# A change to a kernel

A Trainium2 kernel in Tile. Each change is traced through the code before it is run; then its result is given, and at the end why.

## The inputs

From the reference program:

~~~python
D_MODEL = 1024
BATCH = 1
SEQ = 1024
DEPTH = 1
CHUNK = 64
Q_BLOCK = 128
ROPE_THETA = 10000.0
EPS = 1e-6
GN_EPS = 1e-5
NEG_BIG = -1e30
A_HEADS = 8
A_HEAD_DIM = 64
IDX_HEADS = 8
IDX_DIM = 64
TOPK_MAX = 256
A_WIDTH = A_HEADS * A_HEAD_DIM
R_HEADS = 4
R_QK_DIM = 128
R_V_DIM = 256
R_WIDTH = R_HEADS * R_V_DIM
D_FF = 2816
PLE_DIM = 256
IN_SPLITS = (
    A_HEADS * A_HEAD_DIM,
    A_HEAD_DIM,
    A_HEAD_DIM,
    IDX_HEADS * IDX_DIM,
    IDX_DIM,
    IDX_HEADS,
    R_HEADS * R_QK_DIM,
    R_HEADS * R_QK_DIM,
    R_HEADS * R_V_DIM,
    R_HEADS * R_V_DIM,
    D_MODEL,
    D_MODEL,
)
IN_WIDTH = sum(IN_SPLITS)
kernel_name = 'hybrid_dsa_retention_macaron'
_drawn_inputs = setup_inputs
def setup_inputs(seed: int = 0) -> dict:
    key = jax.random.key(seed)
    ks = jax.random.split(key, 24)
    f32 = jnp.float32
    def w(k, shape, fan_in, scale=1.0):
        return jax.random.normal(k, shape, f32) * (scale * fan_in ** -0.5)
    def gain(k, shape):
        return 1.0 + 0.05 * jax.random.normal(k, shape, f32)
    offsets = jax.random.randint(ks[2], (BATCH, 1), 0, 4096)
    positions = (offsets + jnp.arange(SEQ)[None, :]).astype(jnp.int32)
    return {
        'x': jax.random.normal(ks[0], (BATCH, SEQ, D_MODEL), f32),
        'p': jax.random.normal(ks[1], (DEPTH, BATCH, SEQ, PLE_DIM), f32),
        'positions': positions,
        'ffn1_norm': gain(ks[3], (DEPTH, D_MODEL)),
        'ffn1_w_gate': w(ks[4], (DEPTH, D_MODEL, D_FF), D_MODEL),
        'ffn1_w_up': w(ks[5], (DEPTH, D_MODEL, D_FF), D_MODEL),
        'ffn1_w_down': w(ks[6], (DEPTH, D_FF, D_MODEL), D_FF, 0.5),
        'mix_norm': gain(ks[7], (DEPTH, D_MODEL)),
        'w_in': w(ks[8], (DEPTH, D_MODEL, IN_WIDTH), D_MODEL),
        'ret_gn': gain(ks[9], (DEPTH, R_WIDTH)),
        'w_branch_a': w(ks[10], (DEPTH, A_WIDTH, D_MODEL), A_WIDTH),
        'w_branch_b': w(ks[11], (DEPTH, R_WIDTH, D_MODEL), R_WIDTH),
        'w_out': w(ks[12], (DEPTH, D_MODEL, D_MODEL), D_MODEL, 0.5),
        'ffn2_norm': gain(ks[13], (DEPTH, D_MODEL)),
        'ffn2_w_gate': w(ks[14], (DEPTH, D_MODEL, D_FF), D_MODEL),
        'ffn2_w_up': w(ks[15], (DEPTH, D_MODEL, D_FF), D_MODEL),
        'ffn2_w_down': w(ks[16], (DEPTH, D_FF, D_MODEL), D_FF, 0.5),
        'ple_norm': gain(ks[17], (DEPTH, D_MODEL)),
        'w_ple_gate': w(ks[18], (DEPTH, D_MODEL, D_MODEL), D_MODEL),
        'w_ple_proj': w(ks[19], (DEPTH, PLE_DIM, D_MODEL), PLE_DIM, 0.5),
        'final_norm': gain(ks[20], (D_MODEL,)),
    }
def setup_inputs(seed=0):
    import zlib
    import numpy as np
    out = dict(_drawn_inputs(seed))
    spreads = {}
    factors = {'ffn1_norm': 5.371,
     'mix_norm': 3.309,
     'ret_gn': 7.422,
     'ffn2_norm': 5.402,
     'ple_norm': 8.0}
    for name, (base, spread) in spreads.items():
        noise = np.random.default_rng([zlib.crc32(name.encode()), seed]).standard_normal(out[name].shape)
        drawn = base * np.exp(spread * noise) if base else spread * noise
        out[name] = __import__('jax').numpy.asarray(drawn.astype(out[name].dtype))
    for name, factor in factors.items():
        out[name] = (out[name] * factor).astype(out[name].dtype)
    return out
~~~

## The kernel

This version passes the check below. Parts that the changes do not touch are left out, as marked.

~~~python
from contextlib import ExitStack
import numpy as np
import concourse.bass as bass
import concourse.tile as tile
from concourse import mybir
from concourse._compat import with_exitstack
from concourse.masks import make_identity
F32 = mybir.dt.float32
F32R = mybir.dt.float32r
BF = mybir.dt.bfloat16
I32 = mybir.dt.int32
U32 = mybir.dt.uint32
AF = mybir.ActivationFunctionType
OP = mybir.AluOpType
PSUM = bass.MemoryType.PSUM
DRAM = bass.MemoryType.DRAM
P = 128
S = 1024
D = 1024
NB = S // P
KT = D // P
FF = 2816
NF = FF // P
EPS = 1e-6
GN_EPS = 1e-5
NEG = -1e30
GUARD = 0.5 * NEG
TOPK = 256
RH = 4
TWO_PI = 2.0 * np.pi
MAGIC = 1.5 * 2.0**23
W_PAIRS = 6
W_RAW = 2
N_BEFORE = 8
N_RET = [2, 2, 2, 2]
IDX_FILL = [0, 0, 0, 8, 8, 8, 16, 16]
IDX_TURN = [0.2, 0.45, 0.7]
QR_BUFS = 1
DRAIN = 4
RET_FILL = [0] + [4] * 32 + [0, 8, 8]
MERGE_FILL = 24
RET_STAGES = [(6, 4, 'store'), (5, 2, 'cross'), (0, 3, 'values'), (6, 1, 'turn'), (3, 2, 'inner'), (4, 2, 'state')]
ATT_TURN = [3, 6]
def _consts():
    g = 1.0 - 2.0 ** (-5.0 - np.arange(RH, dtype=np.float64))
    j = np.arange(P)
    dist = np.abs(j[:, None] - j[None, :])
    seen = (j[:, None] // 64) <= (j[None, :] // 64)
    dm = np.stack([np.where(seen, gg ** dist, 0.0) * P**-0.5 for gg in g], 1)
    dq = np.stack([gg ** (j + 1.0) for gg in g], 1)
    dk = np.stack([gg ** (127.0 - j) * P**-0.5 for gg in g], 1)
    inv = np.concatenate([10000.0 ** (-np.arange(h, dtype=np.float64) / h) for h in (32, 64)])
    inv = np.broadcast_to(inv[None], (P, 96))
    cst = np.concatenate([dm.reshape(P, RH * P), dq, dk, inv], 1).astype(np.float32)
    bits = np.broadcast_to((1 << np.arange(30, -1, -1)).astype(np.int32)[None], (P, 31))
    return np.ascontiguousarray(cst), np.ascontiguousarray(bits)
C_DM, C_DQ, C_DK, C_INV = 0, 512, 516, 520
GAMMA_BLK = [float((1.0 - 2.0 ** (-5.0 - h)) ** 128) for h in range(RH)]
def _two_pi_parts():
    c1 = np.floor(TWO_PI * 2**9) / 2**9
    c2 = np.floor((TWO_PI - c1) * 2**21) / 2**21
    c3 = TWO_PI - c1 - c2
    return float(c1), float(c2), float(np.float32(c3))
class Weights:
    def __init__(self, nc, pool, jobs):
        self.nc, self.jobs = nc, jobs
        self.raw_free = [pool.tile([P, 1024], F32, name=f"wraw{i}") for i in range(W_RAW)]
        self.free = [(pool.tile([P, 1024], F32R, name=f"wh{i}"), pool.tile([P, 1024], F32R, name=f"wl{i}"))
                     for i in range(W_PAIRS)]
        self.raw, self.pair = [], {}
        self.rows = {j[0]: j[1] for j in jobs}
        self.loaded = 0
    def load(self):
        key, k, c, side, pieces = self.jobs[self.loaded]
        t = self.raw_free.pop(0)
        v = t[:, : k * c].rearrange("p (k c) -> p k c", k=k)
        for c0, c1, ap in pieces:
            self.nc.sync.dma_start(v[:, :, c0:c1], ap)
        self.raw.append((key, k, c, side, t))
        self.loaded += 1
    def pump(self):
        while True:
            while self.loaded < len(self.jobs) and self.raw_free:
                self.load()
            if not self.raw or not self.free:
                return
            key, k, c, side, t = self.raw.pop(0)
            h, l = slot = self.free.pop(0)
            n = k * c
            self.nc.scalar.activation(h[:, :n], t[:, :n], AF.Copy)
            eng = self.nc.gpsimd if side else self.nc.vector
            eng.tensor_tensor(l[:, :n], t[:, :n], h[:, :n].bitcast(F32), op=OP.subtract)
            self.raw_free.append(t)
            self.pair[key] = slot, tuple(x[:, :n].rearrange("p (k c) -> p k c", k=k) for x in slot)
    def __getitem__(self, key):
        return self.pair[key][1]
    def release(self, key):
        self.free.append(self.pair.pop(key)[0])
        self.pump()
def weave(*lists):
    items = []
    for a, l in enumerate(lists):
        for i, f in enumerate(l):
            items.append(((i + 0.5) / len(l), a, i, f))
    for _, _, _, f in sorted(items, key=lambda t: t[:3]):
        f()
@with_exitstack
def hybrid_block_kernel(
    ctx: ExitStack, tc: tile.TileContext,
    x, p, positions, ffn1_norm, ffn1_w_gate, ffn1_w_up, ffn1_w_down,
    mix_norm, w_in, ret_gn, w_branch_a, w_branch_b, w_out,
    ffn2_norm, ffn2_w_gate, ffn2_w_up, ffn2_w_down,
    ple_norm, w_ple_gate, w_ple_proj, final_norm, cst, bits, out,
):
    nc = tc.nc
    base = ctx.enter_context(tc.tile_pool(name="base", bufs=1))
    wpool = ctx.enter_context(tc.tile_pool(name="weights", bufs=1))
    dram = ctx.enter_context(tc.tile_pool(name="spill", bufs=1, space=DRAM))
    def krows(w, c0, c1, k0, k1):
        return w.rearrange("(k p) c -> p k c", p=P)[:, k0:k1, c0:c1]
    ctx.enter_context(tc.manual_schedule(engines={mybir.EngineType.PE}))
    def krows(w, c0, c1, k0, k1):
        return w.rearrange("(k p) c -> p k c", p=P)[:, k0:k1, c0:c1]
    jobs = []
    def tile_job(key, w, f, nk=KT, n=1, side=False):
        jobs.append((key, nk, n * P, side, [(0, n * P, krows(w, f * P, (f + n) * P, 0, nk))]))
    def ffn_jobs(name, wg, wu, wd):
        def dn(f):
            jobs.append(((name, "d", f), 1, D, False, [(0, D, krows(wd, 0, D, f, f + 1))]))
        for f in range(NF):
            tile_job((name, "g", f), wg, f)
            tile_job((name, "u", f), wu, f)
            if f % 2 == 0 and f >= 2:
                dn(f - 2)
                dn(f - 1)
        dn(NF - 2)
        dn(NF - 1)
    def group_jobs(name, w, cols, nk=KT, step=None, side=False):
        n = sum(c1 - c0 for c0, c1 in cols)
        step = step or 1024 // n
        for k in range(0, nk, step):
            pieces, at = [], 0
            for c0, c1 in cols:
                pieces.append((at, at + c1 - c0, krows(w, c0, c1, k, k + step)))
                at += c1 - c0
            jobs.append(((name, k // step), step, n, side, pieces))
    def half(i):
        return slice(512 * i, 512 * i + 512)
    w_in0 = w_in[0]
    AQ, AK, IQ, IK, RQ, RK, RV, RG, GA, GB = 0, 512, 640, 1152, 1224, 1736, 2248, 3272, 4296, 5320
    TILES = [(RG, f) for f in range(8)] + [(c, f) for f in range(8) for c in (GB, GA)]
    def gate_jobs(n0, n1):
        for c, f in TILES[n0:n1]:
            c0 = c + f * P
            jobs.append(((c, f), KT, P, True, [(0, P, krows(w_in0, c0, c0 + P, 0, KT))]))
    ffn_jobs("f1", ffn1_w_gate[0], ffn1_w_up[0], ffn1_w_down[0])
    group_jobs("sm", w_in0, [(AK, AK + 128), (IK, IK + 72)], step=4)
# ... lines 158 to 165 left out
    group_jobs("aq", w_in0, [(AQ, AQ + 512)], side=True)
    gate_jobs(at_tile, len(TILES))
    for i in range(2):
        for f in range(0, 8, 2):
# ... lines 170 to 175 left out
    for i in range(2):
        group_jobs(("pg", i), w_ple_gate[0], [(512 * i, 512 * i + 512)])
        group_jobs(("pp", i), w_ple_proj[0], [(512 * i, 512 * i + 512)], nk=2)
    W = Weights(nc, wpool, jobs)
    ident = base.tile([P, P], F32, name="ident")
    cs = base.tile([P, 616], F32, name="cs")
    uh = base.tile([P, KT, S], F32R, name="uh")
    ul = base.tile([P, KT, S], F32R, name="ul")
    rope_t = base.tile([P, NB, 2, 96], F32, name="rope_t")
    mhalf = base.tile([P, 1], F32, name="mhalf")
    def tok(b):
        return slice(b * P, (b + 1) * P)
    def prod(ps, terms):
        n = len(terms)
        for i, (a, b) in enumerate(terms):
            nc.tensor.matmul(ps, a, b, start=i == 0, stop=i == n - 1)
    def split3(ah, al, bh, bl):
        return [(ah, bh), (ah, bl), (al, bh)]
    def split_out(src, h, l):
        nc.scalar.activation(h, src, AF.Copy)
        nc.vector.tensor_sub(l, src, h.bitcast(F32))
    banks = {}
    def bank_plan(**tags):
        if "ctx" in banks:
            banks["ctx"].close()
        banks["ctx"] = ExitStack()
        banks["pool"] = banks["ctx"].enter_context(tc.tile_pool(name="ps", bufs=1, space=PSUM))
        banks["tags"] = tags
    def bank(tag, name, shape=(P, 512)):
        return banks["pool"].tile(list(shape), F32, name=name, tag=tag, bufs=banks["tags"][tag])
    def u_block(b):
        return (lambda k: uh[:, k, tok(b)], lambda k: ul[:, k, tok(b)])
    def gemm(name, b, nk, lhs=None, cols=512, tag="mm", parts=1, last=NB - 1, into=None):
        lh, ll = lhs or u_block(b)
        per = W.rows[name, 0]
        box = [] if into is None else [into]
        def piece(k0, k1):
            if not box:
                box.append(bank(tag, "prod"))
            for k in range(k0, k1):
                wh, wl = W[name, k // per]
                for i, (a, w) in enumerate(split3(lh(k), ll(k), wh[:, k % per], wl[:, k % per])):
                    nc.tensor.matmul(box[0][:, :cols], a, w, start=k == 0 and i == 0, stop=k == nk - 1 and i == 2)
                if b == last and k % per == per - 1:
                    W.release((name, k // per))
        cut = [nk * i // parts for i in range(parts + 1)]
        return [lambda k0=k0, k1=k1: piece(k0, k1) for k0, k1 in zip(cut, cut[1:])], box
    def product(name, b, nk, lhs=None, cols=512, tag="mm"):
        fs, box = gemm(name, b, nk, lhs, cols, tag)
        fs[0]()
        return box[0]
    class Norm:
        def __init__(self, pool, gain):
            self.pool, self.x = pool, {}
            self.g = pool.tile([P, D], F32, name="gain", tag="gain", bufs=1)
            nc.sync.dma_start(self.g, bass.AP(tensor=gain.tensor, offset=gain.offset,
                                              ap=[[0, P], [1, D]]))
        def scaled(self, src, b):
            xn = self.pool.tile([P, D], F32, name="xn", tag="xn", bufs=2)
            st = self.pool.tile([P, 2], F32, name="nst", tag="nst", bufs=4)
            nc.scalar.activation(xn, src, AF.Square, accum_out=st[:, 0:1])
            nc.vector.tensor_scalar(st[:, 0:1], st[:, 0:1], 1.0 / D, EPS, op0=OP.mult, op1=OP.add)
            nc.gpsimd.tensor_tensor(st[:, 1:2], st[:, 0:1], mhalf, op=OP.pow)
            nc.vector.scalar_tensor_tensor(xn, src, st[:, 1:2], self.g, op0=OP.mult, op1=OP.mult)
            self.x[b] = xn
            return xn
        def turn(self, b, q=None):
            turned(self.x[b], b, q)
    def turned(x, b, q=None):
        for q in range(2) if q is None else (q,):
            ps = bank("tr", "ntr")
            for i in range(4):
                k = 4 * q + i
                nc.tensor.transpose(ps[:, i * P:(i + 1) * P], x[:, k * P:(k + 1) * P], ident)
            split_out(ps.rearrange("p (k t) -> p k t", k=4),
                      uh[:, 4 * q:4 * q + 4, tok(b)], ul[:, 4 * q:4 * q + 4, tok(b)])
    def ffn(name, hres, hid_pool, first, finished, tail):
        hid = {}
        def gate_up(f):
            (gh, gl), (vh, vl) = W[name, "g", f], W[name, "u", f]
            hh = hid_pool.tile([P, S], F32R, name=f"hh{f}", tag="hh", bufs=3)
            hl = hid_pool.tile([P, S], F32R, name=f"hl{f}", tag="hl", bufs=3)
            hid[f] = (hh, hl)
            for i in range(2):
                ts = half(i)
                pg = bank("mm", "pg")
                prod(pg, [t for k in range(KT) for t in split3(gh[:, k], gl[:, k], uh[:, k, ts], ul[:, k, ts])])
                if f == 0 and i == 0:
                    first[0]()
                pu = bank("mm", "pu")
                prod(pu, [t for k in range(KT) for t in split3(vh[:, k], vl[:, k], uh[:, k, ts], ul[:, k, ts])])
                if f == 0 and i == 0:
                    first[1]()
                a = hid_pool.tile([P, 512], F32, name="sg", tag="sg", bufs=2)
# ... lines 270 to 274 left out
        def down(f0, last):
            fs = (f0, f0 + 1)
            for b in range(NB):
                for i in range(2):
                    pd = bank("dn", "pd")
                    terms = []
                    for f in fs:
                        (hh, hl), (wh, wl) = hid[f], W[name, "d", f]
                        terms += split3(hh[:, tok(b)], hl[:, tok(b)], wh[:, 0, half(i)], wl[:, 0, half(i)])
                    prod(pd, terms)
                    nc.vector.scalar_tensor_tensor(hres[:, b, half(i)], pd, 0.5, hres[:, b, half(i)],
                                                   op0=OP.mult, op1=OP.add)
                    if b == NB - 1 and i == 1:
                        for f in fs:
                            W.release((name, "d", f))
# ... lines 290 to 294 left out
        for f in range(NF):
            gate_up(f)
            if f % 2 == 0 and f >= 2:
                down(f - 2, False)
        down(NF - 2, True)
    bank_plan(mm=3, dn=3, tr=2)
    npx = ExitStack()
    npool = npx.enter_context(tc.tile_pool(name="norm1", bufs=1, side="right"))
    ffn1 = ExitStack()
    hpool = ffn1.enter_context(tc.tile_pool(name="hres1", bufs=1))
    hres = hpool.tile([P, NB, D], F32, name="hres")
    x0 = x[0]
    for b in range(NB):
        nc.sync.dma_start(hres[:, b], x0[tok(b), :])
        if b == 0:
            norm = Norm(npool, ffn1_norm[0])
        if b in (2, 3):
            W.load()
    nc.sync.dma_start(cs, cst)
    nc.vector.memset(mhalf, -0.5)
    make_identity(nc, ident)
# ... lines 316 to 319 left out
    def rope_tables(rp, b0, n):
        c1, c2, c3 = _two_pi_parts()
        pi = rp.tile([P, n], I32, name="pi")
        pf = rp.tile([P, n], F32, name="pf")
        nc.sync.dma_start(pi, positions[0].rearrange("(b p) -> p b", p=P)[:, b0:b0 + n])
        nc.vector.tensor_copy(pf, pi)
        ang = rp.tile([P, n, 96], F32, name="ang")
        kk = rp.tile([P, n, 96], F32, name="kk")
        kh = rp.tile([P, n, 96], F32, name="kh")
        for b in range(n):
            nc.vector.tensor_scalar(ang[:, b], cs[:, C_INV:C_INV + 96], pf[:, b:b + 1], None, op0=OP.mult)
        nc.vector.tensor_scalar(kk, ang, float(np.float32(1.0 / TWO_PI)), MAGIC, op0=OP.mult, op1=OP.add)
        nc.vector.tensor_scalar(kk, kk, -MAGIC, None, op0=OP.add)
        nc.vector.tensor_scalar(kh, kk, 2.0**-11, MAGIC, op0=OP.mult, op1=OP.add)
        nc.vector.tensor_scalar(kh, kh, -MAGIC, 2.0**11, op0=OP.add, op1=OP.mult)
        nc.vector.tensor_sub(kk, kk, kh)
        for c in (c1, c2, c3):
            for k in (kh, kk):
                nc.vector.scalar_tensor_tensor(ang, k, -c, ang, op0=OP.mult, op1=OP.add)
        lim = float(np.nextafter(np.float32(np.pi), np.float32(0)))
        nc.vector.tensor_scalar(ang, ang, lim, -lim, op0=OP.min, op1=OP.max)
        nc.scalar.activation(rope_t[:, b0:b0 + n, 1], ang, AF.Sin)
        nc.scalar.activation(kk, ang, AF.Abs)
        nc.vector.tensor_scalar(kk, kk, -1.0, float(np.pi / 2), op0=OP.mult, op1=OP.add)
        nc.scalar.activation(rope_t[:, b0:b0 + n, 0], kk, AF.Sin)
    rt_pool = ffn1.enter_context(tc.tile_pool(name="rt", bufs=1))
    hid_pool = ffn1.enter_context(tc.tile_pool(name="hid1", bufs=1))
    def first_turns(norm, hres, bs):
        def go():
            for b in bs:
                if b not in norm.x:
                    norm.scaled(hres[:, b], b)
                norm.turn(b)
        return go
    def first_tables():
        first_turns(norm, hres, (6, 7))()
        for b in range(0, NB, 4):
            rope_tables(rt_pool, b, 4)
    hspill = dram.tile([P, NB, D], F32, name="hspill")
    nx = {}
    def normed(gain, hres, spill=None):
        def finished(b):
            if spill is not None:
                nc.sync.dma_start(spill[:, b], hres[:, b])
            if b == 0:
                nx["n"] = Norm(npool, gain)
            nx["n"].scaled(hres[:, b], b)
        return finished
    def turn(b, q=None):
        return lambda: nx["n"].turn(b, q)
    ix = {}
    def sm_product(b):
        if b % 2 == 0:
            ix["sm", b] = bank("mm", "psm", (P, 2, 256))
        return gemm("sm", b, KT, cols=200, into=ix["sm", b & ~1][:, b % 2], parts=2)[0]
    def sm_part(b, j):
        def go():
            if j == 0:
                ix["parts"] = sm_product(b)
            ix["parts"][j]()
        return go
    tail = {(b, i): [turn(b - 3, i)] for b in range(3, NB) for i in range(2)}
    for b in range(3):
        for j in range(2):
            tail[b + 4, 1].append(sm_part(b, j))
    tail[NB - 1, 1] += [sm_part(3, 0), sm_part(3, 1), turn(5, 0), sm_part(4, 0), turn(5, 1), sm_part(4, 1),
                        turn(6, 0), sm_part(5, 0), turn(6, 1), sm_part(5, 1)]
    ffn("f1", hres, hid_pool, [first_turns(norm, hres, (4, 5)), first_tables], normed(mix_norm[0], hres, hspill), tail)
    ffn1.close()
    mix = ExitStack()
    mpool = mix.enter_context(tc.tile_pool(name="mix", bufs=1))
    NSC = P * NB * (NB + 1) // 2
    akh = mpool.tile([P, S], F32R, name="akh")
    akl = mpool.tile([P, S], F32R, name="akl")
    vhl = mpool.tile([P, NB, P], F32R, name="vhl")
    def sco(b):
        return P * b * (b + 1) // 2
    def scb(b, t=None):
        return (sc if t is None else t)[:, sco(b):sco(b) + P * (b + 1)]
    def bc(ap, n):
        return ap[:, None, :].to_broadcast([P, n, ap.shape[-1]])
    def rope(src, n, hd, b, dst, tmp, eng):
        o = 0 if hd == 32 else 32
        co = rope_t[:, b, 0, o:o + hd]
        si = rope_t[:, b, 1, o:o + hd]
        for i in range(2):
            nc.vector.tensor_tensor(tmp[:, :, i], src[:, :, i], bc(co, n), op=OP.mult)
        nc.vector.scalar_tensor_tensor(dst[:, :, 0], src[:, :, 1], -1.0, bc(si, n), op0=OP.mult, op1=OP.mult)
        nc.vector.tensor_tensor(dst[:, :, 1], src[:, :, 0], bc(si, n), op=OP.mult)
        eng.tensor_tensor(dst, dst, tmp, op=OP.add)
    def rope_twice(src, n, b, pool, name, bufs):
        r = pool.tile([P, n, 2, 2, 32], F32, name=name, tag=name, bufs=bufs)
        rope(src, n, 32, b, r[:, :, 0], r[:, :, 1], nc.vector)
        nc.scalar.activation(r[:, :, 1], r[:, :, 0], AF.Copy)
        return r.rearrange("p n d a c -> p n (d a c)")
    def stacked_queries(q, qt, g, tag):
        ps = bank(tag, "qtr", (P, 4, P))
        for i in range(4):
            nc.tensor.transpose(ps[:, i], q[:, 4 * g + i], ident)
        o = qt[:, 4 * g:4 * g + 4]
        nc.scalar.activation(o, ps, AF.Copy)
        nc.vector.tensor_sub(o[64:], ps[64:], o[64:].bitcast(F32))
    sx = ExitStack()
    ph = ExitStack()
    wk = ph.enter_context(tc.tile_pool(name="idx", bufs=2))
    kkh = wk.tile([P, S], F32R, name="kkh", bufs=1)
    kkl = wk.tile([P, S], F32R, name="kkl", bufs=1)
    rls = [wk.tile([P, 512], F32, name=f"rl{i}", bufs=1) for i in range(3)]
    qts = [wk.tile([P, 8, P], F32R, name=f"qt{i}", bufs=1) for i in range(2)]
    def iq_rotate(b):
        pq = ix.pop(("pq", b))
        ix["q", b] = rope_twice(pq.rearrange("p (n a c) -> p n a c", n=8, a=2), 8, b, wk, "qr", QR_BUFS)
    small = wk.tile([P, NB, 200], F32, name="small", bufs=1)
    keys = wk.tile([P, NB, 2, 2, 2, 32], F32, name="keys", bufs=1)
    wa = wk.tile([P, 2, NB, 8], F32, name="wa", bufs=1)
    def sm_keep(b):
        nc.scalar.activation(small[:, b:b + 2], ix.pop(("sm", b))[:, :, :200], AF.Copy)
    def sm_finish(b0, b1):
# ... lines 438 to 445 left out
        t = wk.tile([P, 4, 2, 2, 32], F32, name="ktmp", tag="ktmp", bufs=1)[:, :n]
# ... lines 447 to 456 left out
    def iq_gemm(b):
        fs, box = gemm("iq", b, KT, parts=8)
        def done():
            ix["pq", b] = box[0]
            iq_rotate(b)
        return fs + [done]
    def idx_turn(b):
        def queries(g):
            stacked_queries(ix["q", b], qts[b % 2], g, "tr")
        def both_keys():
            k = keys[:, b].rearrange("p n d a c -> p n (d a c)")
            ps = bank("tr", "ktr", (P, 2, P))
            for i, (h, l) in enumerate(((akh, akl), (kkh, kkl))):
                nc.tensor.transpose(ps[:, i], k[:, i], ident)
            for i, (h, l) in enumerate(((akh, akl), (kkh, kkl))):
                split_out(ps[:, i], h[:, tok(b)], l[:, tok(b)])
        return [both_keys, lambda: queries(0), lambda: queries(1)]
# ... lines 474 to 499 left out
    fk = fillx.enter_context(tc.tile_pool(name="fill", bufs=1, side="right"))
    gnt = fk.tile([P, 8], F32, name="gnt")
    nc.sync.dma_start(gnt, ret_gn[0].rearrange("(t p) -> p t", p=P), single_packet=False)
    sc = sx.enter_context(tc.tile_pool(name="sc", bufs=1, side="right")).tile([P, NSC], F32, name="sc")
    gspill = {c: dram.tile([P, KT, S], F32, name=f"gspill{c}") for c in (RG, GA, GB)}
    yrspill = dram.tile([P, KT, S], F32, name="yrspill")
    raw_gates, at = {}, {}
    def gate_half(c, f, i):
        box = []
        def piece(k):
# ... lines 510 to 518 left out
            t = fk.tile([P, 512], F32, name="gt", tag="gt", bufs=2)
# ... lines 520 to 526 left out
    def gate_pieces(n):
        r = gate_work[:n]
        del gate_work[:n]
        return r
# ... lines 531 to 545 left out
    mpool2 = mix.enter_context(tc.tile_pool(name="mix2", bufs=1))
    for f in gate_pieces(8 * 2 * N_BEFORE - sum(IDX_FILL)):
        f()
    bias = mpool2.tile([P, NSC], BF, name="bias")
    sel = sx.enter_context(tc.tile_pool(name="sel", bufs=1, side="right"))
    J0 = 2
    NJ = NB - J0
    thr = sel.tile([P, NJ], U32, name="thr")
    cand = sel.tile([P, NJ], U32, name="cand")
    cnt = sel.tile([P, NJ], F32, name="cnt")
    hit = sel.tile([P, NJ], U32, name="hit")
    bt = sel.tile([P, 31], U32, name="bt")
    seen = sel.tile([P, 1], F32, name="seen")
    one = sel.tile([P, 1], F32, name="one")
    eq = sel.tile([P, 512], F32, name="eq")
    rank = sel.tile([P, 512], F32, name="rank")
    junk = eq.bitcast(BF)
    def selection():
        nc.sync.dma_start(bt, bits.bitcast(U32))
        def count(t, op):
            for j in range(NJ):
                x_ = scb(J0 + j)
                nc.vector.scalar_tensor_tensor(junk[:, : x_.shape[-1]], x_, t[:, j:j + 1],
                                               one.to_broadcast([P, x_.shape[-1]]), op0=op, op1=OP.mult,
                                               accum_out=cnt[:, j:j + 1])
        nc.vector.memset(one, 1.0)
# ... lines 572 to 585 left out
        nc.vector.tensor_scalar(need, tf, GUARD, None, op0=OP.is_gt)
        nc.vector.tensor_scalar(cnt, cnt, -1.0, float(TOPK), op0=OP.mult, op1=OP.add)
        nc.vector.tensor_tensor(need, need, cnt, op=OP.mult)
        for j in range(NJ):
            x_ = scb(J0 + j)
            n = x_.shape[-1]
            tj = tf[:, j:j + 1]
            for c0 in range(0, n, 512):
                xc = x_[:, c0:min(c0 + 512, n)]
                w = xc.shape[-1]
                e, r = eq[:, :w], rank[:, :w]
                nc.vector.tensor_scalar(e, xc, tj, None, op0=OP.is_equal)
                start = 0.0
                if c0:
                    nc.vector.tensor_copy(seen, rank[:, 511:512])
                    start = seen
                nc.vector.tensor_tensor_scan(r, e, e, start, op0=OP.add, op1=OP.max)
                nc.vector.scalar_tensor_tensor(e, r, need[:, j:j + 1], e, op0=OP.is_le, op1=OP.mult)
                nc.vector.scalar_tensor_tensor(e, xc, tj, e, op0=OP.is_gt, op1=OP.add)
                nc.vector.tensor_scalar(scb(J0 + j, bias)[:, c0:c0 + w], e, -1.0, -NEG, op0=OP.add, op1=OP.mult)
        for b in range(J0):
            x_ = scb(b)
            e = eq[:, : x_.shape[-1]]
            nc.vector.tensor_scalar(e, x_, GUARD, None, op0=OP.is_gt)
            nc.vector.tensor_scalar(scb(b, bias), e, -1.0, -NEG, op0=OP.add, op1=OP.mult)
    bank_plan(mm=3, r=5)
    ph = ExitStack()
    wk = ph.enter_context(tc.tile_pool(name="ret", bufs=2))
    units = [(h, b) for h in range(RH) for b in range(NB)]
    R = {}
    def ret_gemm(n):
        h, b = units[n]
        fs, box = gemm(("r", h), b, KT, parts=8)
        def done():
            ps = box[0]
            qk = wk.tile([P, 2, 2, 64], F32, name="qk", tag="qk", bufs=2)
            tmp = wk.tile([P, 2, 2, 64], F32, name="qktmp", tag="qktmp", bufs=1)
            rope(ps[:, 0:256].rearrange("p (n a c) -> p n a c", n=2, a=2), 2, 64, b, qk, tmp, nc.gpsimd)
            v = wk.tile([P, 2, 256], F32R, name="v", tag="v", bufs=2)
            split_out(ps[:, 256:512], v[:, 0], v[:, 1])
            sg = wk.tile([P, 2, P], F32, name="sg", tag="sg", bufs=4)
            nc.sync.dma_start(sg, gspill[RG][:, 2 * h:2 * h + 2, tok(b)])
            R[n, "v"], R[n, "sg"] = v, sg
            R[n, "qk"] = qk.rearrange("p n a c -> p n (a c)")
        return fs, done
    def ret_turn(n):
        h, b = units[n]
        qk = R.pop((n, "qk"))
        pt = bank("r", "pqkt", (P, 256))
        for i in range(2):
            nc.tensor.transpose(pt[:, i * P:(i + 1) * P], qk[:, i], ident)
        t = wk.tile([P, 2, 256], F32R, name="qkt", tag="qkt", bufs=2)
        split_out(pt, t[:, 0], t[:, 1])
        R[n, "t"] = t
        if b < NB - 1:
            kd = wk.tile([P, 2, P], F32R, name="kd", tag="kd", bufs=2)
# ... lines 642 to 646 left out
    def ret_inner(n):
        h, b = units[n]
        t = R[n, "t"]
        ps = bank("r", "pst", (P, P))
        prod(ps, split3(t[:, 0, P:], t[:, 1, P:], t[:, 0, :P], t[:, 1, :P]))
        a = wk.tile([P, P], F32, name="stf", tag="stf", bufs=2)
        nc.vector.tensor_tensor(a, ps, cs[:, C_DM + P * h:C_DM + P * (h + 1)], op=OP.mult)
        s = wk.tile([P, 2, P], F32R, name="sts", tag="sts", bufs=2)
        nc.scalar.activation(s[:, 0], a, AF.Copy)
        nc.gpsimd.tensor_tensor(s[:, 1], a, s[:, 0].bitcast(F32), op=OP.subtract)
        R[n, "s"] = s
    def ret_state(n):
        h, b = units[n]
        if b == NB - 1:
            return
        kd, v = R.pop((n, "kd")), R[n, "v"]
        ps = bank("r", "pkv", (P, 256))
        prod(ps, split3(kd[:, 0], kd[:, 1], v[:, 0], v[:, 1]))
        sf = wk.tile([P, 256], F32, name="sf", tag="sf", bufs=2)
        if b == 0:
            nc.vector.tensor_copy(sf, ps)
        else:
            nc.vector.scalar_tensor_tensor(sf, R[n - 1, "sf"], GAMMA_BLK[h], ps, op0=OP.mult, op1=OP.add)
        sh = wk.tile([P, 256], F32R, name="sh", tag="sh", bufs=2)
        sl = wk.tile([P, 256], F32R, name="sl", tag="sl", bufs=2)
        nc.scalar.activation(sh, sf, AF.Copy)
        nc.gpsimd.tensor_tensor(sl, sf, sh.bitcast(F32), op=OP.subtract)
        R[n, "sf"], R[n, "S"] = sf, (sh, sl)
    def ret_cross(n):
        h, b = units[n]
        y = wk.tile([P, 256], F32, name="y", tag="y", bufs=4)
        R[n, "y"] = y
        t = R.pop((n, "t"))
        if b == 0:
            return
        ps = bank("r", "pc", (P, 256))
        prod(ps, split3(t[:, 0, :P], t[:, 1, :P], *R.pop((n - 1, "S"))))
        nc.scalar.activation(y, ps, AF.Copy, scale=cs[:, C_DQ + h:C_DQ + h + 1])
    def ret_values(n):
        h, b = units[n]
        s, v, y = R.pop((n, "s")), R.pop((n, "v")), R.pop((n, "y"))
        ps = bank("r", "py", (P, 256))
        prod(ps, split3(s[:, 0], s[:, 1], v[:, 0], v[:, 1]))
        if b > 0:
            nc.vector.tensor_tensor(y, y, ps, op=OP.add)
        else:
            nc.vector.tensor_copy(y, ps)
        bs = wk.tile([P, 6], F32, name="bs", tag="bs", bufs=2)
        mv = wk.tile([P, 4], F32, name="mv", tag="mv", bufs=2)
        nc.vector.bn_stats(bs, y)
        nc.vector.bn_aggr(mv[:, 0:2], bs)
        nc.vector.tensor_scalar(mv[:, 2:3], mv[:, 1:2], GN_EPS, None, op0=OP.add)
        nc.gpsimd.tensor_tensor(mv[:, 3:4], mv[:, 2:3], mhalf, op=OP.pow)
        nc.vector.tensor_scalar(y, y, mv[:, 0:1], mv[:, 3:4], op0=OP.subtract, op1=OP.mult)
        R[n, "z"] = y
    def ret_store(n):
        h, b = units[n]
        z = R.pop((n, "z"))
        ps = bank("r", "pyt", (P, 256))
        for i in range(2):
            nc.tensor.transpose(ps[:, i * P:(i + 1) * P], z[:, i * P:(i + 1) * P], ident)
        t = R.pop((n, "sg"))
        nc.vector.tensor_tensor(t, t, ps.rearrange("p (a c) -> p a c", a=2), op=OP.mult)
        nc.sync.dma_start(yrspill[:, 2 * h:2 * h + 2, tok(b)], t)
    PAIRS = [(7, 0), (6, 1), (5, 2), (4, 3)]
    def aq_gemm(b):
        fs, box = gemm("aq", b, KT, parts=8, last=PAIRS[-1][1])
        def done():
            at["q", b] = rope_twice(box[0].rearrange("p (n a c) -> p n a c", n=8, a=2), 8, b, wq, "aqr", 1)
        return fs + [done]
    def aq_turn(b, g, tag):
        def go():
            if g == 0:
                at["qt", b] = wq.tile([P, 8, P], F32R, name="qt", tag="qt", bufs=4)
            stacked_queries(at["q", b], at["qt", b], g, tag)
        return go
    NU = len(units)
    wqx = ExitStack()
    for n in range(NU + DRAIN):
        if n == NU:
            selection()
            sx.close()
            wq = wqx.enter_context(tc.tile_pool(name="attq", bufs=2, side="right"))
        done, fs = None, [lambda: None] * 8
        if n < NU:
            fs, done = ret_gemm(n)
        elif n < NU + 2:
            fs = aq_gemm(PAIRS[0][n - NU])
            done = fs.pop()
        fs = [[f] for f in fs]
        g = gate_pieces(RET_FILL[n])
        for i, f in enumerate(g):
            fs[(i * 8 + 4) // len(g)].append(f)
        for i in range(8):
            for f in fs[i]:
                f()
            for pos, lag, f in RET_STAGES:
                if pos == i and 0 <= n - lag < NU:
                    {"store": ret_store, "cross": ret_cross, "values": ret_values, "turn": ret_turn,
                     "inner": ret_inner, "state": ret_state}[f](n - lag)
            if n >= NU + 1 and n < NU + 3 and i == 4:
                for g in range(2):
                    aq_turn(PAIRS[0][n - NU - 1], g, "r")()
        if done:
            done()
    ph.close()
    bank_plan(lg=3, pt=2, pv=1, mm=2)
    yaspill = dram.tile([4, P, 2, S], F32, name="yaspill")
    ph = ExitStack()
    wk = ph.enter_context(tc.tile_pool(name="att", bufs=2))
    NC = P * (NB + 1)
    def att_logits(n):
        i, h = divmod(n, 8)
        L = wk.tile([P, NC], F32, name="L", tag="L", bufs=3)
        at[n, "L"] = L
        o = 0
        for b in PAIRS[i]:
            width = P * (b + 1)
            m = wk.tile([P, 4], F32, name="m", tag="m", bufs=6)
            top = -3e38
            for c, c0 in enumerate(range(0, width, 512)):
                c1 = min(c0 + 512, width)
                ps = bank("lg", "plg")[:, : c1 - c0]
                qt = at["qt", b][:, h]
                prod(ps, [(qt, akh[:, c0:c1]), (qt, akl[:, c0:c1])])
                nc.vector.tensor_tensor_reduce(out=L[:, o + c0:o + c1], in0=ps, in1=scb(b, bias)[:, c0:c1],
                                               scale=1.0, scalar=top, op0=OP.add, op1=OP.max,
                                               accum_out=m[:, 2 + c:3 + c])
                top = m[:, 2 + c:3 + c]
# ... lines 776 to 778 left out
            nc.vector.reciprocal(m[:, 0:1], m[:, 0:1])
            nc.gpsimd.tensor_tensor(l, l, m[:, 0:1].to_broadcast([P, width]), op=OP.mult)
            o += width
    def att_turn(n, part):
        L = at[n, "L"]
        if part == 0:
            at[n, "pT"] = wk.tile([P, NB + 1, 2, P], F32R, name="pT", tag="pT", bufs=2)
        pT = at[n, "pT"]
        for t0 in ((0, 4), (8,))[part]:
            t1 = min(t0 + 4, NB + 1)
            ps = bank("pt", "ppt")[:, : (t1 - t0) * P]
            for t in range(t0, t1):
                nc.tensor.transpose(ps[:, (t - t0) * P:(t - t0 + 1) * P], L[:, t * P:(t + 1) * P], ident)
            split_out(ps.rearrange("p (t c) -> p t c", c=P), pT[:, t0:t1, 0], pT[:, t0:t1, 1])
    def att_values(n):
        i, h = divmod(n, 8)
        pT = at.pop((n, "pT"))
        pv = bank("pv", "ppv", (P, 2, 2, P))
        t = 0
        for j, b in enumerate(PAIRS[i]):
            for s in range(b + 1):
                nc.tensor.matmul(pv[:, j].rearrange("p a c -> p (a c)"), vhl[:, s],
                                 pT[:, t].rearrange("p a c -> p (a c)"), start=s == 0, stop=s == b)
                t += 1
        y = wk.tile([P, 2, P], F32, name="ya", tag="ya", bufs=2)
        nc.scalar.activation(y, pv[:, :, 0], AF.Copy)
        nc.vector.tensor_tensor(y, y, pv[:, :, 1], op=OP.add)
        for j, b in enumerate(PAIRS[i]):
            nc.sync.dma_start(yaspill[h // 2, :, h % 2, tok(b)], y[:, j])
    rest = (len(gate_work) - MERGE_FILL) // 8
    NA = 8 * len(PAIRS)
    for n in range(NA + 2):
        i, h = divmod(n, 8)
        if h == 0 and n < NA:
            other = gate_pieces(8 * (rest * (i + 1) // len(PAIRS) - rest * i // len(PAIRS)))
            if i < len(PAIRS) - 1:
                q0, q1 = (aq_gemm(b) for b in PAIRS[i + 1])
                other = q0 + other[:8] + q1 + other[8:]
            total = len(other)
        fill = [[], [], [], []]
        k = len(other) - (total * (7 - h) // 8 if n < NA - 1 else 0)
        for j in range(k):
            fill[j * 3 // k].append(other.pop(0))
        if n < NA:
            if i < len(PAIRS) - 1 and h in ATT_TURN:
                b = PAIRS[i + 1][ATT_TURN.index(h)]
                aq_turn(b, 0, "pt")()
                fill[2].insert(0, aq_turn(b, 1, "pt"))
            att_logits(n)
        for f in fill[0]:
            f()
        if 0 <= n - 1 < NA:
            att_turn(n - 1, 0)
        for f in fill[1]:
            f()
        if 0 <= n - 2:
            att_values(n - 2)
        for f in fill[2]:
            f()
        if 0 <= n - 1 < NA:
            att_turn(n - 1, 1)
        for f in fill[3]:
            f()
    ph.close()
    wqx.close()
    mix.close()
    bank_plan(mm=3, dn=3, tr=2)
    ph = ExitStack()
    wk = ph.enter_context(tc.tile_pool(name="mrg", bufs=2))
    def load_parts(i):
        r = {}
        for k in [*range(4, 4 + KT), *range(4)]:
            f = wk.tile([P, 512], F32, name="yraw", tag="yraw", bufs=4)
            if k < 4:
                g = wk.tile([P, 512], F32, name="ylow", tag="ylow", bufs=2)
                for x_, t in enumerate((f, g)):
                    for e in range(2):
                        nc.sync.dma_start(t[64 * e:64 * e + 64], yaspill[k, 64 * x_:64 * x_ + 64, e, half(i)])
                nc.gpsimd.tensor_tensor(f, f, g, op=OP.add)
            else:
                nc.sync.dma_start(f, yrspill[:, k - 4, half(i)])
            h = wk.tile([P, 512], F32R, name="yh", tag="yh", bufs=14)
            l = wk.tile([P, 512], F32R, name="yl", tag="yl", bufs=14)
            split_out(f, h, l)
            r[k] = h, l
        return r
    for i in range(2):
        y = load_parts(i)
        if i == 0:
            for f in gate_pieces(len(gate_work)):
                f()
            fillx.close()
        for f in range(8):
            m = []
            for c, w, k0, nk in ((GB, ("bb", i, f), 4, KT), (GA, ("ba", i, f & ~1), 0, 4)):
                sg = wk.tile([P, 512], F32, name="sgl", tag="sgl", bufs=3)
                nc.sync.dma_start(sg, gspill[c][:, f, half(i)])
                if raw_gates[c, f, i]:
                    nc.scalar.activation(sg, sg, AF.Sigmoid)
                wh, wl = W[w]
                o = P * (f % 2) if c == GA else 0
                ps = bank("mm", "pmrg")
                prod(ps, [t for k in range(nk)
                          for t in split3(wh[:, k, o:o + P], wl[:, k, o:o + P], *y[k0 + k])])
                if c == GB or f % 2:
                    W.release(w)
                nc.vector.tensor_tensor(sg, sg, ps, op=OP.mult)
                m.append(sg)
            nc.vector.tensor_tensor(m[0], m[0], m[1], op=OP.add)
            split_out(m[0], uh[:, f, half(i)], ul[:, f, half(i)])
    ph.close()
    late = ExitStack()
    rpool = late.enter_context(tc.tile_pool(name="res", bufs=1))
    hres = rpool.tile([P, NB, D], F32, name="hres2")
    npool = late.enter_context(tc.tile_pool(name="norm2", bufs=1))
    for b in range(NB):
        nc.sync.dma_start(hres[:, b], hspill[:, b])
    finished = normed(ffn2_norm[0], hres)
    for i in range(2):
        for b in range(NB):
            ps = product(("o", i), b, KT)
            r = hres[:, b, half(i)]
            nc.vector.tensor_tensor(r, r, ps, op=OP.add)
            if i == 1:
                finished(b)
                if b >= 2:
                    turn(b - 2)()
    ph = ExitStack()
    hid_pool = ph.enter_context(tc.tile_pool(name="hid2", bufs=1))
    norm2 = nx["n"]
    gl = {}
    def ple_gate(b, i=0, parts=1):
        fs, box = gemm(("pg", i), b, KT, parts=parts)
        def done():
            t = npool.tile([P, 512], F32, name="sgp", tag="sgp", bufs=3)
            nc.scalar.activation(t, box[0], AF.Sigmoid)
            gl[b] = t
        return fs + [done]
    def all_of(*fs):
        def go():
            for f in fs:
                f()
        return go
# ... lines 922 to 926 left out
    ffn("f2", hres, hid_pool, [lambda: norm2.turn(6), lambda: norm2.turn(7)], normed(ple_norm[0], hres), tail)
    ph.close()
    ph = ExitStack()
    wk = ph.enter_context(tc.tile_pool(name="ple", bufs=2))
    pth = wk.tile([P, 2, S], F32R, name="pth", bufs=1)
    ptl = wk.tile([P, 2, S], F32R, name="ptl", bufs=1)
    p0 = p[0, 0]
    def turn_p(b):
        t = wk.tile([P, 256], F32, name="praw", tag="praw", bufs=4)
        nc.sync.dma_start(t, p0[tok(b), :])
        ps = bank("tr", "ptr", (P, 256))
        for i in range(2):
            nc.tensor.transpose(ps[:, i * P:(i + 1) * P], t[:, i * P:(i + 1) * P], ident)
        split_out(ps.rearrange("p (k t) -> p k t", k=2), pth[:, :, tok(b)], ptl[:, :, tok(b)])
    o0 = out[0]
    def embedded(i, b):
        pp = product(("pp", i), b, 2, (lambda k: pth[:, k, tok(b)], lambda k: ptl[:, k, tok(b)]), tag="dn")
        t = gl.pop(b)
        nc.vector.tensor_tensor(t, t, pp, op=OP.mult)
        r = hres[:, b, half(i)]
        nc.vector.tensor_tensor(r, r, t, op=OP.add)
        if i == 1:
            nc.sync.dma_start(o0[tok(b), :], fin.scaled(hres[:, b], b))
    turn_p(0)
    weave(ple_gate(3, 0, 8), [turn(7, 0), turn(7, 1)])
    fin = Norm(npool, final_norm)
    for i in range(2):
        for b in range(NB):
            if i == 0 and b + 1 < NB:
                turn_p(b + 1)
            if b not in gl:
                for f in ple_gate(b, i):
                    f()
            embedded(i, b)
    ph.close()
    late.close()
    banks["ctx"].close()
_INS = ["x", "p", "positions", "ffn1_norm", "ffn1_w_gate", "ffn1_w_up", "ffn1_w_down", "mix_norm", "w_in", "ret_gn",
        "w_branch_a", "w_branch_b", "w_out", "ffn2_norm", "ffn2_w_gate", "ffn2_w_up", "ffn2_w_down", "ple_norm",
        "w_ple_gate", "w_ple_proj", "final_norm"]
_OUTS = [((1, 1024, 1024), "float32")]
def kernel(**inputs):
    import concourse.bacc as _bacc
    from concourse.bass_utils import run_bass_kernel_spmd as _run
    nc = _bacc.Bacc("TRN2", target_bir_lowering=False, num_devices=1)
    arrays, args = {}, []
    given = [(n, np.ascontiguousarray(inputs[n])) for n in _INS]
    cst, bits = _consts()
    for name, a in given + [("cst", cst), ("bits", bits)]:
        arrays[f"in_{name}_dram"] = a
        args.append(nc.dram_tensor(f"in_{name}_dram", a.shape, mybir.dt.from_np(a.dtype), kind="ExternalInput").ap())
    for i, (shape, dtype) in enumerate(_OUTS):
        dt = mybir.dt.from_np(np.dtype(dtype))
        args.append(nc.dram_tensor(f"out_{i}_dram", shape, dt, kind="ExternalOutput").ap())
    with tile.TileContext(nc) as tc:
        hybrid_block_kernel(tc, *args)
    r = _run(nc, [arrays], core_ids=[0])
    return r.results[0]["out_0_dram"]
~~~

## The check

Each version is built for the chip and then run in the instruction-level simulator with its race detector on. The run must end, and the outputs must be finite and agree with the reference within bounds. A version can fail by a data race, a semaphore race, a deadlock, NaN or inf, wrong values, a read of memory that it has not written, or a refusal by the build. The simulator fills memory that was never written with NaN and refuses most reads of bytes that still belong to an earlier tile. Tile gives a tile its slot at its first write; tiles of one tag take their slots in the order in which the code first writes them, while other ready work may be reordered; a deadlock over slots is found when the kernel is built.

## Change 1, to the kernel above

~~~diff
--- before.py
+++ after.py
@@ -38,6 +38,7 @@
 QR_BUFS = 1
 DRAIN = 4
 RET_FILL = [0] + [4] * 32 + [0, 8, 8]
+ATT_BANKS = dict(mm=2, pv=1, pt=2, lg=3)
 MERGE_FILL = 24
 RET_STAGES = [(6, 4, 'store'), (5, 2, 'cross'), (0, 3, 'values'), (6, 1, 'turn'), (3, 2, 'inner'), (4, 2, 'state')]
 ATT_TURN = [3, 6]
@@ -194,15 +195,20 @@
     def split_out(src, h, l):
         nc.scalar.activation(h, src, AF.Copy)
         nc.vector.tensor_sub(l, src, h.bitcast(F32))
-    banks = {}
+    banks = {"tags": [], "ctx": []}
     def bank_plan(**tags):
-        if "ctx" in banks:
-            banks["ctx"].close()
-        banks["ctx"] = ExitStack()
-        banks["pool"] = banks["ctx"].enter_context(tc.tile_pool(name="ps", bufs=1, space=PSUM))
-        banks["tags"] = tags
+        new = list(tags.items())
+        keep = 0
+        while keep < len(new) and banks["tags"][keep:keep + 1] == [new[keep]]:
+            keep += 1
+        while len(banks["ctx"]) > keep:
+            banks["ctx"].pop().close()
+        for tag, n in new[keep:]:
+            banks["ctx"].append(ExitStack())
+            banks[tag] = banks["ctx"][-1].enter_context(tc.tile_pool(name=f"ps_{tag}", bufs=n, space=PSUM))
+        banks["tags"] = new
     def bank(tag, name, shape=(P, 512)):
-        return banks["pool"].tile(list(shape), F32, name=name, tag=tag, bufs=banks["tags"][tag])
+        return banks[tag].tile(list(shape), F32, name=name, tag=tag)
     def u_block(b):
         return (lambda k: uh[:, k, tok(b)], lambda k: ul[:, k, tok(b)])
     def gemm(name, b, nk, lhs=None, cols=512, tag="mm", parts=1, last=NB - 1, into=None):
@@ -750,7 +756,7 @@
         if done:
             done()
     ph.close()
-    bank_plan(lg=3, pt=2, pv=1, mm=2)
+    bank_plan(**ATT_BANKS)
     yaspill = dram.tile([4, P, 2, S], F32, name="yaspill")
     ph = ExitStack()
     wk = ph.enter_context(tc.tile_pool(name="att", bufs=2))
@@ -813,7 +819,7 @@
             other = gate_pieces(8 * (rest * (i + 1) // len(PAIRS) - rest * i // len(PAIRS)))
             if i < len(PAIRS) - 1:
                 q0, q1 = (aq_gemm(b) for b in PAIRS[i + 1])
-                other = q0 + other[:8] + q1 + other[8:]
+                other = q0 + q1 + other
             total = len(other)
         fill = [[], [], [], []]
         k = len(other) - (total * (7 - h) // 8 if n < NA - 1 else 0)
@@ -848,14 +854,15 @@
     def load_parts(i):
         r = {}
         for k in [*range(4, 4 + KT), *range(4)]:
-            f = wk.tile([P, 512], F32, name="yraw", tag="yraw", bufs=4)
             if k < 4:
-                g = wk.tile([P, 512], F32, name="ylow", tag="ylow", bufs=2)
-                for x_, t in enumerate((f, g)):
-                    for e in range(2):
-                        nc.sync.dma_start(t[64 * e:64 * e + 64], yaspill[k, 64 * x_:64 * x_ + 64, e, half(i)])
-                nc.gpsimd.tensor_tensor(f, f, g, op=OP.add)
+                t = wk.tile([P, 2, 512], F32, name="yparts", tag="yparts", bufs=2)
+                for e in range(2):
+                    nc.sync.dma_start(t[64 * e:64 * e + 64],
+                                      yaspill[k, :, e, half(i)].rearrange("(x d) q -> d x q", x=2))
+                f = t[:, 0]
+                nc.gpsimd.tensor_tensor(f, f, t[:, 1], op=OP.add)
             else:
+                f = wk.tile([P, 512], F32, name="yraw", tag="yraw", bufs=3)
                 nc.sync.dma_start(f, yrspill[:, k - 4, half(i)])
             h = wk.tile([P, 512], F32R, name="yh", tag="yh", bufs=14)
             l = wk.tile([P, 512], F32R, name="yl", tag="yl", bufs=14)
@@ -960,7 +967,7 @@
             embedded(i, b)
     ph.close()
     late.close()
-    banks["ctx"].close()
+    bank_plan()
 _INS = ["x", "p", "positions", "ffn1_norm", "ffn1_w_gate", "ffn1_w_up", "ffn1_w_down", "mix_norm", "w_in", "ret_gn",
         "w_branch_a", "w_branch_b", "w_out", "ffn2_norm", "ffn2_w_gate", "ffn2_w_up", "ffn2_w_down", "ple_norm",
         "w_ple_gate", "w_ple_proj", "final_norm"]
~~~

### Trace

1. The hunks, in order.
 - `ATT_BANKS` holds mm=2, pv=1, pt=2, lg=3, the old numbers in a new order.
 - `bank_plan` and `bank` give each PSUM tag its own pool, and pools in a common prefix of two plans stay open.
 - `bank_plan(**ATT_BANKS)` replaces the literal call.
 - `other = q0 + q1 + other` puts the second query product before the gate pieces; it touches tags `aqr` and `mm`.
 - `load_parts` replaces `ylow` by `yparts` [P, 2, 512], 2 slots; `yraw` goes from 4 slots to 3 and serves only k >= 4.
 - The closing line becomes `bank_plan()`.

2. PSUM plans. The first plan, mm=3, dn=3, tr=2, meets `banks["tags"]` equal to [], so keep is 0 and three pools open with 8 banks. At mm=3, r=5 the total is 8 whichever prefix stays. At the attention plan mm goes from 3 to 2, so keep is 0; all pools pop last first and 2+1+2+3 = 8 banks open. The merge plan again has keep 0 and 3+3+2 = 8. One plan may sit in the left-out lines 474 to 499, so its prefix is not judged.

3. Does `bank` ever meet a stale pool? `banks[tag]` is rewritten for each tag in `new[keep:]`, and kept tags still point to an open pool. No tag is called "tags" or "ctx". Each requested shape is at most 512 fp32 per partition, one 2 KiB bank, as the Trainium skill's PSUM page sizes it. `bank_plan()` with no tags pops everything. Nothing fails here.

4. Reordered products: trip counts. `TILES` has 24 entries, 2 halves of 8 pieces each, 384 in all. 128 are consumed before retention and `RET_FILL` sums to 144, which leaves 112. `rest = (112 - 24) // 8` is 11, so the blocks take 16, 24, 24 and 24 pieces (8 pieces per half is inferred from `8 * 2 * N_BEFORE`). Each of q0 and q1 is 9 functions, `done` being index 8 and 17.
 - i=0: total 34; cumulative counts at h=0..4 are 5, 9, 13, 17, 22. q0's `done` runs at h=1 and q1's at h=4. The turns of q0 run at h=3, so q0's `aqr` tile is finished first.
 - i=1 and i=2: total 42; counts 6, 11, 16, 21. At h=3 k is 5, indices 16 to 20, and `fill[j * 3 // k]` puts 16 and 17 in `fill[0]`. Thus q1's `done` comes before `fill[2].insert(0, aq_turn(b, 1, "pt"))`, q0's last reader.

5. `aqr` has one slot. Does that inversion close a cycle? q1's rope on the Vector engine must wait for PE transposes of q0 that are written later. PE keeps written order: after index 16 come 18 and 19 in `fill[1]`, with `att_turn(n - 1, 0)` and `att_values(n - 2)` around them, then the second q0 turn. Index 18 needs an mm bank: q1 holds one of two, and q0's was freed by its rope at h=1, so one is free and no third mm tile is needed in that span. The turn needs a `pt` bank, freed by split work that does not read the rope. `qt` has 4 slots, and the block before last no longer uses its two. Vector work is not under the manual schedule, so ready splits pass the waiting rope. No cycle follows from the printed lines.

6. Weights under this order. aq's four pairs are released at b == 3, which is q1 of i=2, now earlier. `release` only pumps further jobs sooner, and the gate keys still come in job order. Closed.

7. The new load: `yaspill[k, :, e, half(i)]` is [128, 512]; `"(x d) q -> d x q"` with x=2 gives [64, 2, 512], which matches `t[64 * e:64 * e + 64]`. `t[:, 0]` receives rows 0..63 and `t[:, 1]` rows 64..127, as f and g did. Both halves e are written before the add, so all 128 partitions are filled. GpSimd adds SBUF to SBUF, and partitions step only in dim 0 on the SBUF side. Values and legality hold.

8. What does it cost in space? Old: `yraw` 4*2048 + `ylow` 2*2048 = 12,288 bytes per partition. New: `yraw` 3*2048 + `yparts` 2*4096 = 14,336. Growth is 2,048, and the phase must be added in bytes.
 - base: ident 512, cs 2,464, uh and ul 65,536, rope_t 6,144, mhalf 32 padded: 74,688.
 - weights: 2*4,096 + 12*4,096 = 57,344. Running sum 132,032.
 - mrg: 14,336 + `yh` 28,672 + `yl` 28,672 + `sgl` 6,144 = 77,824. Running sum 209,856.
 - fill on the right: `gt` 2*2,048 + gnt 32 = 4,128. Sum 213,984.

9. The limit and the overlap. The Trainium skill's SBUF page gives 224 KiB active less 16 KiB of descriptor scratch, 208 KiB = 212,992. The old sum, 211,936, fits with 1,056 to spare; the new one is 992 over. Is fill really open with mrg? `wk` is entered before the loop, and `fillx.close()` stands inside the i == 0 trip, after `load_parts(0)`. The two pools therefore overlap, and the remaining gate pieces still use `gt`.

10. A cross-check on that limit from attention: 132,032 + mix 12,288 + bias 9,216 + attq 20,480 + att (13,824 + 192 + 18,432 + 2,048) + fill 4,128 = 212,640, which fits by 352. The count agrees with a limit of 208 KiB. One escape remains: `sgl` is first written after fill closes, so an allocator that reserved tags late could avoid the overlap. The printed lines show one pool with one lifetime, which counts `sgl` throughout.

11. Weighing. The PSUM pools, load shapes and reordered products hold, the reorder leaving a small deadlock risk through the single `aqr` slot. The merge pool beside the open fill pool exceeds SBUF by 992 bytes on every schedule, and that is met at build time. The forecast is a refusal for lack of space.

Verdict before the run: the build refuses it (chance of passing: 27 in 100).

### Result

The version was refused by the build.

~~~text
ValueError: Not enough space for pool "mrg" with 76 kb per partition, max_allocated=0 in MemoryType.SB. There was 74.875 kb per partition left
  Pool allocated at kernel.py:853
  line 989, in kernel: hybrid_block_kernel(tc, *args)
~~~

## Trying a fix

Steps 8 and 9 found this: the 77,824 bytes of `mrg` are the message's 76 kb. Its 74.875 kb left is 76,672 bytes, so 1,152 must go. One `yraw` slot supplies 2,048 and keeps both `yparts` slots, which the change introduced.

~~~diff
--- before.py
+++ after.py
@@ -863,5 +863,5 @@
                 nc.gpsimd.tensor_tensor(f, f, t[:, 1], op=OP.add)
             else:
-                f = wk.tile([P, 512], F32, name="yraw", tag="yraw", bufs=3)
+                f = wk.tile([P, 512], F32, name="yraw", tag="yraw", bufs=2)
                 nc.sync.dma_start(f, yrspill[:, k - 4, half(i)])
             h = wk.tile([P, 512], F32R, name="yh", tag="yh", bufs=14)
~~~

`mrg` falls to 75,776 bytes, 74 kb, which leaves 896 bytes spare. Each `yraw` slot is freed by its own two split operations, so two slots only make a later load wait and form no cycle. The refusal may have hidden a deadlock over the single `aqr` slot, where the second query product now finishes before the first one's last turn. The printed order shows no cycle there, so a pass is more likely. Chance of passing: 77 in 100.

The patched version passed the check.

The pass confirms that 896 spare bytes suffice and that the single `aqr` slot did not deadlock here. It does not test each hunk alone, and the patched version was not run on a chip. The patch cures the fault for the check. It gives up one more `yraw` load in flight; `yparts` keeps its two slots. One slot fewer of `yh` or of `yl` would free the same 2,048 bytes, and 13 slots still hold the 12 tiles that one `load_parts` writes of that tag; that variant was not run.

## Why change 1 failed

A pool needs its whole size, slots times slot bytes summed over its tags, free beside every pool open where it is entered. The rule comes from the build's message. Before the change `mrg` took 75,776 bytes: four `yraw` and two `ylow` slots of one width stayed inside the space left by the open `fill` pool. The doubled slot width of `yparts` outgrew the one `yraw` slot given back.

On a chip. The build refuses this version, so no program exists and nothing reaches a chip.

The trace in hindsight. The forecast of a refusal was right. Steps 8 and 9 decided it, and the overlap with `fill` is real.

Step 8's "Sum 213,984" is 160 bytes too small against the limit of 212,992: the space reported as left implies 136,320 bytes held, where the trace counted 136,160. The origin of the 160 is not shown.

So step 9's "992 over" is 1,152, repeated in step 11 as "exceeds SBUF by 992 bytes", and "1,056 to spare" is 896. Step 10 starts from the same base, weights and fill figures and the same limit, so its "fits by 352" is too large by the same 160: at most 192 bytes are free there.

The reported pool size settles step 10's doubt: `sgl` is counted in full. The patched version keeps the single `aqr` slot, the reordered products and the PSUM pools and passes, so the risk left open in step 11 did not come true in the check. Step 4's piece count was marked as inferred, and step 2 left an unseen plan open.

To carry over. When two tiles are merged into one wider tile, recompute the pool from slot count times slot bytes for every tag, and add the pools still open where it is entered, such as one closed only inside the following loop.
